# Final stage of the second feed-forward product: the last token tile's accumulator split over two PSUM banks, and one output quarter moved to the tensor and scalar engines

A Trainium2 kernel in Tile, reviewed for correctness before it was run.

## The reference

~~~python
import math
import jax, jax.numpy as jnp
from jax import lax
import numpy as np
D_MODEL = 2048
BATCH = 1
SEQ = 256
DEPTH = 1
GRID_W = 64
WIN_H = 8
WIN_W = 16
Q_BLOCK = 128
HEAD_DIM = 128
NA_WIDTH = D_MODEL // 2
NA_HEADS = NA_WIDTH // HEAD_DIM
SSM_WIDTH = D_MODEL // 4
SSM_CH = 16
SSM_GROUPS = SSM_WIDTH // SSM_CH
SSM_STATE = 64
MEM_WIDTH = D_MODEL // 4
MEM_HEADS = 4
MEM_HEAD_DIM = MEM_WIDTH // MEM_HEADS
N_MEM = 256
MIX_WIDTH = NA_WIDTH + SSM_WIDTH + MEM_WIDTH
IN_WIDTH = 3 * NA_WIDTH + SSM_WIDTH + MEM_WIDTH
D_FF = 4 * D_MODEL
EPS = 1e-6
DT_MIN = 1e-3
DT_MAX = 1e-1
LAM_RE_MAX = -1e-4
kernel_name = "hybrid_natten_s5_memory_block"
def rmsnorm(x, g):
    xf = x.astype(jnp.float32)
    y = xf * lax.rsqrt(jnp.mean(xf * xf, axis=-1, keepdims=True) + EPS)
    return (y * g.astype(jnp.float32)).astype(x.dtype)
def neighbourhood_tables(S):
    rows = S // GRID_W
    kh = min(WIN_H, rows)
    kw = min(WIN_W, GRID_W)
    t = jnp.arange(S, dtype=jnp.int32)
    r = t // GRID_W
    c = t % GRID_W
    rs = jnp.clip(r - kh // 2, 0, rows - kh)
    cs = jnp.clip(c - kw // 2, 0, GRID_W - kw)
    kr = rs[:, None, None] + jnp.arange(kh, dtype=jnp.int32)[None, :, None]
    kc = cs[:, None, None] + jnp.arange(kw, dtype=jnp.int32)[None, None, :]
    nbr = (kr * GRID_W + kc).reshape(S, kh * kw)
    off = ((kr - r[:, None, None] + WIN_H - 1) * (2 * WIN_W - 1)
           + (kc - c[:, None, None] + WIN_W - 1)).reshape(S, kh * kw)
    return nbr, off
def neighbourhood_attention(q, k, v, rpb):
    B, S, H, Dh = q.shape
    nbr, off = neighbourhood_tables(S)
    nk = nbr.shape[1]
    nb = S // Q_BLOCK
    rpb_flat = rpb.reshape(H, -1).astype(jnp.float32)
    scale = Dh ** -0.5
    qb = q.reshape(B, nb, Q_BLOCK, H, Dh).transpose(1, 0, 2, 3, 4)
    def block(args):
        q_blk, idx, bidx = args
        k_g = k[:, idx]
        v_g = v[:, idx]
        s = jnp.einsum('bqhd,bqkhd->bhqk', q_blk, k_g,
                       preferred_element_type=jnp.float32) * scale + rpb_flat[:, bidx][None]
        p = jax.nn.softmax(s, axis=-1).astype(v.dtype)
        return jnp.einsum('bhqk,bqkhd->bqhd', p, v_g)
    out = lax.map(block, (qb, nbr.reshape(nb, Q_BLOCK, nk), off.reshape(nb, Q_BLOCK, nk)))
    return out.transpose(1, 0, 2, 3, 4).reshape(B, S, H * Dh)
def s5_direction(u, lam_re, lam_im, log_dt, b_re, b_im, c_re, c_im, reverse):
    lam = lax.complex(jnp.minimum(lam_re.astype(jnp.float32), LAM_RE_MAX),
                      lam_im.astype(jnp.float32))
    dt = jnp.exp(log_dt.astype(jnp.float32))[:, None]
    lam_bar = jnp.exp(lam * dt)
    b = lax.complex(b_re.astype(jnp.float32), b_im.astype(jnp.float32))
    b_bar = ((lam_bar - 1.0) / lam)[..., None] * b
    bu = jnp.einsum('bsgc,gpc->bsgp', u.astype(jnp.complex64), b_bar)
    a = jnp.broadcast_to(lam_bar, bu.shape)
    def combine(e1, e2):
        a1, x1 = e1
        a2, x2 = e2
        return a1 * a2, a2 * x1 + x2
    _, h = lax.associative_scan(combine, (a, bu), axis=1, reverse=reverse)
    c = lax.complex(c_re.astype(jnp.float32), c_im.astype(jnp.float32))
    return jnp.einsum('bsgp,gcp->bsgc', h, c).real
def s5_mixer(u_flat, lam_re, lam_im, log_dt, b_re, b_im, c_re, c_im, d, w_glu, b_glu):
    B, S, _ = u_flat.shape
    u = u_flat.reshape(B, S, SSM_GROUPS, SSM_CH).astype(jnp.float32)
    y_f = s5_direction(u, lam_re[0], lam_im[0], log_dt[0], b_re[0], b_im[0], c_re[0], c_im[0], False)
    y_b = s5_direction(u, lam_re[1], lam_im[1], log_dt[1], b_re[1], b_im[1], c_re[1], c_im[1], True)
    y = (y_f + y_b + d.astype(jnp.float32) * u).reshape(B, S, SSM_WIDTH)
    y = jax.nn.gelu(y)
    y = y * jax.nn.sigmoid(y @ w_glu.astype(jnp.float32) + b_glu.astype(jnp.float32))
    return y.astype(u_flat.dtype)
def memory_cross_attention(q_flat, mem, mem_norm, w_mem_kv):
    B, S, _ = q_flat.shape
    q = q_flat.reshape(B, S, MEM_HEADS, MEM_HEAD_DIM)
    kv = rmsnorm(mem, mem_norm) @ w_mem_kv
    M = kv.shape[1]
    k, v = jnp.split(kv, 2, axis=-1)
    k = k.reshape(B, M, MEM_HEADS, MEM_HEAD_DIM)
    v = v.reshape(B, M, MEM_HEADS, MEM_HEAD_DIM)
    s = jnp.einsum('bshd,bmhd->bhsm', q, k, preferred_element_type=jnp.float32) * MEM_HEAD_DIM ** -0.5
    p = jax.nn.softmax(s, axis=-1).astype(v.dtype)
    return jnp.einsum('bhsm,bmhd->bshd', p, v).reshape(B, S, MEM_WIDTH)
def setup_inputs(seed: int = 0) -> dict:
    key = jax.random.key(seed)
    ks = jax.random.split(key, 32)
    L = DEPTH
    f32 = jnp.float32
    def dense(k, shape, fan_in):
        return jax.random.normal(k, shape, f32) * fan_in ** -0.5
    def gain(k, shape):
        return 1.0 + 0.02 * jax.random.normal(k, shape, f32)
    n = jnp.arange(SSM_STATE, dtype=f32)
    G, P, Cg = SSM_GROUPS, SSM_STATE, SSM_CH
    return {
        "x": jax.random.normal(ks[0], (BATCH, SEQ, D_MODEL), f32),
        "mem": jax.random.normal(ks[1], (BATCH, N_MEM, D_MODEL), f32),
        "norm_mix_pre": gain(ks[2], (L, D_MODEL)),
        "w_in": dense(ks[3], (L, D_MODEL, IN_WIDTH), D_MODEL),
        "na_rpb": 0.02 * jax.random.normal(ks[4], (L, NA_HEADS, 2 * WIN_H - 1, 2 * WIN_W - 1), f32),
        "ssm_lam_re": -0.5 + 0.01 * jax.random.normal(ks[5], (L, 2, G, P), f32),
        "ssm_lam_im": math.pi * n + 0.01 * jax.random.normal(ks[6], (L, 2, G, P), f32),
        "ssm_log_dt": jax.random.uniform(ks[7], (L, 2, G), f32, math.log(DT_MIN), math.log(DT_MAX)),
        "ssm_b_re": dense(ks[8], (L, 2, G, P, Cg), 2 * Cg),
        "ssm_b_im": dense(ks[9], (L, 2, G, P, Cg), 2 * Cg),
        "ssm_c_re": dense(ks[10], (L, 2, G, Cg, P), 2 * P),
        "ssm_c_im": dense(ks[11], (L, 2, G, Cg, P), 2 * P),
        "ssm_d": jax.random.normal(ks[12], (L, G, Cg), f32),
        "w_glu": dense(ks[13], (L, SSM_WIDTH, SSM_WIDTH), SSM_WIDTH),
        "b_glu": 0.01 * jax.random.normal(ks[14], (L, SSM_WIDTH), f32),
        "mem_norm": gain(ks[15], (L, D_MODEL)),
        "w_mem_kv": dense(ks[16], (L, D_MODEL, 2 * MEM_WIDTH), D_MODEL),
        "out_norm_na": gain(ks[17], (L, NA_WIDTH)),
        "out_norm_ssm": gain(ks[18], (L, SSM_WIDTH)),
        "out_norm_mem": gain(ks[19], (L, MEM_WIDTH)),
        "w_out": dense(ks[20], (L, MIX_WIDTH, D_MODEL), MIX_WIDTH),
        "norm_mix_post": gain(ks[21], (L, D_MODEL)),
        "norm_mlp_pre": gain(ks[22], (L, D_MODEL)),
        "w_ff1": dense(ks[23], (L, D_MODEL, D_FF), D_MODEL),
        "w_ff2": dense(ks[24], (L, D_FF, D_MODEL), D_FF),
        "norm_mlp_post": gain(ks[25], (L, D_MODEL)),
    }
def reference(x, mem, norm_mix_pre, w_in, na_rpb, ssm_lam_re, ssm_lam_im, ssm_log_dt,
              ssm_b_re, ssm_b_im, ssm_c_re, ssm_c_im, ssm_d, w_glu, b_glu, mem_norm,
              w_mem_kv, out_norm_na, out_norm_ssm, out_norm_mem, w_out, norm_mix_post,
              norm_mlp_pre, w_ff1, w_ff2, norm_mlp_post):
    B, S, _ = x.shape
    for l in range(DEPTH):
        h = rmsnorm(x, norm_mix_pre[l])
        proj = h @ w_in[l]
        q_na, k_na, v_na, u_ssm, q_mem = jnp.split(
            proj, [NA_WIDTH, 2 * NA_WIDTH, 3 * NA_WIDTH, 3 * NA_WIDTH + SSM_WIDTH], axis=-1)
        hs = (B, S, NA_HEADS, HEAD_DIM)
        y_na = neighbourhood_attention(q_na.reshape(hs), k_na.reshape(hs), v_na.reshape(hs), na_rpb[l])
        y_ssm = s5_mixer(u_ssm, ssm_lam_re[l], ssm_lam_im[l], ssm_log_dt[l], ssm_b_re[l], ssm_b_im[l],
                         ssm_c_re[l], ssm_c_im[l], ssm_d[l], w_glu[l], b_glu[l])
        y_mem = memory_cross_attention(q_mem, mem, mem_norm[l], w_mem_kv[l])
        y = jnp.concatenate([rmsnorm(y_na, out_norm_na[l]),
                             rmsnorm(y_ssm, out_norm_ssm[l]),
                             rmsnorm(y_mem, out_norm_mem[l])], axis=-1)
        x = x + rmsnorm(y @ w_out[l], norm_mix_post[l])
        h = rmsnorm(x, norm_mlp_pre[l])
        f = jnp.square(jax.nn.relu(h @ w_ff1[l])) @ w_ff2[l]
        x = x + rmsnorm(f, norm_mlp_post[l])
    return x
_first_inputs = setup_inputs
def setup_inputs(seed=0):
    import zlib
    import numpy as np
    out = dict(_first_inputs(seed))
    spreads = {}
    factors = {}
    for name, (base, spread) in spreads.items():
        noise = np.random.default_rng([zlib.crc32(name.encode()), seed]).standard_normal(out[name].shape)
        drawn = base * np.exp(spread * noise) if base else spread * noise
        out[name] = __import__('jax').numpy.asarray(drawn.astype(out[name].dtype))
    for name, factor in factors.items():
        out[name] = (out[name] * factor).astype(out[name].dtype)
    return out
_narrow_inputs = setup_inputs
def setup_inputs(seed=0):
    out = dict(_narrow_inputs(seed))
    wider = {'norm_mix_pre': 3.01,
     'na_rpb': 6.47,
     'ssm_lam_re': 12.0,
     'b_glu': 12.0,
     'mem_norm': 5.88,
     'out_norm_na': 6.17,
     'out_norm_ssm': 8.79,
     'out_norm_mem': 9.28,
     'norm_mix_post': 4.21,
     'norm_mlp_pre': 4.79,
     'norm_mlp_post': 5.35}
    for name, times in wider.items():
        mean = out[name].mean()
        out[name] = (mean + times * (out[name] - mean)).astype(out[name].dtype)
    return out
_drawn_inputs = setup_inputs
def setup_inputs(seed=0):
    import zlib
    import numpy as np
    out = dict(_drawn_inputs(seed))
    spreads = {}
    factors = {'ssm_lam_re': 200.0,
     'b_glu': 3.443,
     'ssm_lam_im': 37.344,
     'ssm_log_dt': 38.776,
     'ssm_b_re': 51.688,
     'ssm_b_im': 50.768,
     'ssm_c_re': 51.672,
     'ssm_c_im': 51.4}
    for name, (base, spread) in spreads.items():
        noise = np.random.default_rng([zlib.crc32(name.encode()), seed]).standard_normal(out[name].shape)
        drawn = base * np.exp(spread * noise) if base else spread * noise
        out[name] = __import__('jax').numpy.asarray(drawn.astype(out[name].dtype))
    for name, factor in factors.items():
        out[name] = (out[name] * factor).astype(out[name].dtype)
    return out
~~~

## The kernel before

This version passed the check below.

Parts that the change does not touch are left out, as marked.

~~~python
import math
from contextlib import ExitStack
import numpy as np
import concourse.bass as bass
import concourse.tile as tile
from concourse import mybir
from concourse._compat import with_exitstack
from concourse.masks import make_identity
F32 = mybir.dt.float32
F32R = mybir.dt.float32r
I32 = mybir.dt.int32
AF = mybir.ActivationFunctionType
ALU = mybir.AluOpType
AX = mybir.AxisListType
PSUM = bass.MemoryType.PSUM
S = 256
D = 2048
KT = D // 128
DFF = 4 * D
GRID_W = 64
WIN_H = 8
WIN_W = 16
NAH = 8
MEMH = 4
EPS = 1e-6
LAM_RE_MAX = -1e-4
NB = S // 4
LEV = 6
SCALE = 128 ** -0.5
MASKED = -3.0e38
CH = 8
G1 = 6
HALF = DFF // 2 // 128
LASTK = 12
MARGIN = 200.0
MARGIN1 = 1200.0
SH_V = 1e9
SH_G = 500.0
BACK_V, BACK_G, BACK_A, BACK_TREE = 2600.0, 4000.0, 3000.0, 1700.0
WARM0, WARM1 = 7, 10
SUM_LAG = 5000.0
LAM_BACK = 900.0
GLU_AT = 2
V_PRE, V_MEM, V_NA, V_SSM, V_MO, V_POST, V_MLP, V_BGLU, V_D, NV = 0, 16, 32, 40, 44, 48, 64, 80, 84, 88
# ... lines 45 to 87 left out
def hybrid_kernel(ctx: ExitStack, tc: tile.TileContext, A: dict, out: bass.AP, dbg=None):
# ... lines 89 to 134 left out
    V, G, ACT, PE = (Engine(e, r) for e, r in zip("VGAE", (nc.vector, nc.gpsimd, nc.scalar, nc.tensor)))
    const = ctx.enter_context(tc.tile_pool(name="const", bufs=1))
    wpool = ctx.enter_context(tc.tile_pool(name="wpool", bufs=3))
    small = ctx.enter_context(tc.tile_pool(name="small", bufs=4))
    ps = ctx.enter_context(tc.tile_pool(name="ps", bufs=1, space=PSUM))
    def acc():
        return ps.tile([128, 512], F32, name="acc", tag="bank", bufs=6)
    def att():
        return ps.tile([128, 512], F32, name="att", tag="bank", bufs=6)
    def big():
        return ps.tile([128, 1024], F32, name="big", tag="big", bufs=1)
    def tt(eng, o, a, b, op):
        eng.tensor_tensor(o, a, b, op=op)
    def stt(o, a, s, b, op0, op1):
        V.scalar_tensor_tensor(o, a, s, b, op0=op0, op1=op1)
    def ts(o, a, s1, op0, s2=None, op1=None, eng=None):
        if op1 is None:
            (eng or V).tensor_scalar(o, a, s1, None, op0=op0)
        else:
            (eng or V).tensor_scalar(o, a, s1, s2, op0=op0, op1=op1)
    def act(o, i, f=AF.Copy, **kw):
        ACT.activation(o, i, f, **kw)
    def split_task(h, l, src, g):
# ... lines 158 to 163 left out
    BD2 = const.tile([128, 2, 6, 128], F32, name="BD2")
    V.memset(BD2.rearrange("p a b c -> p (a b c)"), 0.0)
    BD = BD2[:, 0]
    vecs = const.tile([128, NV], F32, name="vecs")
    nc.scalar.dma_start(vecs, A["vecs"])
    dummy = small.tile([128, 2], F32, name="dummy", bufs=1)
    act(dummy, BD[:, 0, 0:2], AF.Exp)
    lam = const.tile([128, 3, 32], F32, name="lam")
# ... lines 172 to 176 left out
    ident = const.tile([128, 128], F32, name="ident")
    make_identity(nc, ident)
    ones = const.tile([128, 2], F32, name="ones")
    G.memset(ones, 1.0)
    mhalf = const.tile([128, 2], F32, name="mhalf")
    G.memset(mhalf, -0.5)
    pmask = const.tile([128, 2], F32, name="pmask")
# ... lines 184 to 187 left out
    BACK = dict(V=BACK_V, G=BACK_G, A=BACK_A, v=BACK_TREE)
# ... lines 189 to 233 left out
    NCHUNK = wsrc.shape[0]
    AHEAD, PREF = 2, 3
# ... lines 236 to 248 left out
    def w_dma(upto):
        while W.nd <= min(upto, NCHUNK - 1):
# ... lines 251 to 253 left out
            W.raw[c] = wpool.tile([128, CH * 128], F32, name="wraw", tag="wraw", bufs=3)
# ... lines 255 to 257 left out
    def conv_high(c):
# ... lines 259 to 262 left out
        W.con[c] = tuple((hold[0] if keep else wpool).tile([128, CH * 128], F32R, name=n, tag=n, bufs=keep or 3)
# ... lines 264 to 296 left out
    def mm3(o, wh, wl, xh, xl, start, stop):
        PE.matmul(o, wh, xh, start=start, stop=False, skip_group_check=True)
        PE.matmul(o, wh, xl, start=False, stop=False, skip_group_check=True)
        PE.matmul(o, wl, xh, start=False, stop=stop, skip_group_check=True)
    def mm_tok(o, fh, fl, wh, wl, start, stop):
        PE.matmul(o, fh, wh, start=start, stop=False, skip_group_check=True)
        PE.matmul(o, fh, wl, start=False, stop=False, skip_group_check=True)
        PE.matmul(o, fl, wh, start=False, stop=stop, skip_group_check=True)
    def rms(srcs, inv, name, bank=att, bcast=True, root=None, copy=True):
        v = small.tile([128, 2], F32, name="rv", tag="rv")
# ... lines 307 to 316 left out
        r = const.tile([128, 2], F32, name="rs_" + name)
# ... lines 318 to 329 left out
        b = const.tile([128, 256], F32, name="rb_" + name, tag="rb", bufs=3)
# ... lines 331 to 339 left out
    def rsqrt(r, v):
        h = small.tile([128, 2], I32, name="rh", tag="rh")
        y = small.tile([128, 2], F32, name="ry", tag="ry")
        t = small.tile([128, 2], F32, name="rt", tag="rt")
# ... lines 344 to 350 left out
    def rsqrt_pool(r, v):
        n = v.shape[1]
        y = small.tile([128, 2], F32, name="ry", tag="ry")[:, 0:n]
        t = small.tile([128, 2], F32, name="rt", tag="rt")[:, 0:n]
# ... lines 355 to 360 left out
    a1 = A1.enter_context(tc.tile_pool(name="a1", bufs=1, side="left"))
    a2 = A2.enter_context(tc.tile_pool(name="a2", bufs=1, side="right"))
    xH = a1.tile([128, KT, 256], F32R, name="xH", tag="x16", bufs=2)
    xL = a1.tile([128, KT, 256], F32R, name="xL", tag="x16", bufs=2)
    xst, mst = {}, {}
    sums = {}
    def x_in(k0, k1):
        q = k0 // 8
        if q not in xst:
            xst[q] = a2.tile([128, 8, 256], F32, name="xst", tag="AB", bufs=2)
        nc.sync.dma_start(xst[q][:, k0 - 8 * q:k1 - 8 * q, :], A["xT"][:, k0:k1, :])
    def m_in(q):
        mst[q] = a1.tile([128, 4, 256], F32, name="mst", tag="xst", bufs=2)
        nc.sync.dma_start(mst[q], A["memT"][:, 4 * q:4 * q + 4, :])
    def sumsq(name, src, eng=None, **kw):
        if name not in sums:
            sums[name] = a1.tile([128, 256], F32, name="sum_" + name, tag="sums", bufs=2)
            act(sums[name], src, AF.Square, **kw)
            return
        q = a1.tile([128, 256], F32, name="sq", tag="sq", bufs=2)
# ... lines 381 to 386 left out
    TOK = D // 2
    def tok_in(name, i):
        tokst[name, i] = a1.tile([128, TOK], F32, name="tokst", tag="v", bufs=2)
        t, h = i // 2, i % 2
        nc.sync.dma_start(tokst[name, i], A[name][:, t, h * TOK:(h + 1) * TOK])
    def tok_sum(name, i):
        if name not in part:
            part[name] = small.tile([128, 2, 2], F32, name="part_" + name, bufs=1)
# ... lines 395 to 398 left out
    def m_prep(k):
        src = mst[k // 4][:, k % 4, :]
        m = a1.tile([128, 2, 256], F32R, name="memS", tag="asb", bufs=4)
# ... lines 402 to 420 left out
    def t32(name):
        return const.tile([128, 32], F32, name=name)
    lr, th, lbr, lbi, cfr, cfi = (t32(n) for n in ("lr", "th", "lbr", "lbi", "cfr", "cfi"))
    pw = a2.tile([128, LEV, 3, 32], F32, name="pw")
    def s32(name):
        return small.tile([128, 32], F32, name=name, tag=name, bufs=1)
    def gs(eng, o, a, s1, op0, s2=None, op1=None):
        if s2 is None and eng is G:
            s2, op1 = 0.0, add
# ... lines 430 to 449 left out
    def exp32(o, x):
        t, n, r = s32("et"), s32("ek"), s32("er")
        ni = small.tile([128, 32], I32, name="eni", tag="eni", bufs=1)
# ... lines 453 to 459 left out
    def lam_list():
        LR, LI, LD = lam[:, 0, :], lam[:, 1, :], lam[:, 2, :]
# ... lines 462 to 533 left out
    uT = a2.tile([128, 4, 256], F32, name="uT")
    U4 = a2.tile([128, 16, NB], F32, name="U4")
    wx = a2.tile([128, 8, 4, 2, 16], F32, name="wx")
    V.memset(wx.rearrange("p n l j b -> p (n l j b)"), 0.0)
    loaded = {}
    def load_b(ut):
        W0[ut] = a2.tile([128, 2, 2, 4, 2, 16], F32, name="W0", tag="W0", bufs=2)
# ... lines 541 to 543 left out
    def prep_b(ut):
        yield from until(lambda: ut in loaded and clk["E"] > loaded[ut][1])
        raw = loaded[ut][0]
        w = a2.tile([128, 2, 2, 4, 4, 16], F32, name="W", tag="W", bufs=1)
        par = a2.tile([128, 4, 2, 2, 4], F32, name="par", tag="par", bufs=1)
# ... lines 549 to 552 left out
        for l in range(4):
# ... lines 554 to 558 left out
            t = a2.tile([128, 2, 2, 4, 16], F32, name="pt", tag="pt", bufs=1)
# ... lines 560 to 568 left out
        if ut % 2 == 0:
            XS[ut // 2] = a2.tile([128, 2, 16, NB], F32, name="XS", tag="AB", bufs=2)
        for d in range(2):
# ... lines 572 to 575 left out
            wt = a2.tile([128, 2, 4, 128], F32, name="W1T", tag="W1T", bufs=2)
# ... lines 577 to 584 left out
    def incr(ut, d, wt, t0):
        yield from until(lambda: ssm_done and clk["E"] > t0 and (d == 0 or (ut, 0) in xs_part))
        p = att()
        X = p.rearrange("p (c q m) -> p c q m", c=2, q=4)
# ... lines 589 to 597 left out
    CCs = [a2.tile([128, 64, 32], F32, name="CC", tag=f"CC{i}") for i in range(2)]
    for t in CCs:
        G.memset(t.rearrange("p n b -> p (n b)"), 0.0)
    def prep_c(ut):
        cw = a2.tile([128, 4, 2, 8, 16], F32, name="Cw", tag="ps" if ut < 2 else "W", bufs=1)
# ... lines 603 to 606 left out
        for l in range(1, 4):
            C, L = cw[:, l - 1], cw[:, l]
            t = a2.tile([128, 2, 8, 16], F32, name="pt", tag="pt", bufs=1)
# ... lines 610 to 620 left out
    def k0(ut):
# ... lines 622 to 630 left out
        BD = BD2[:, ut % 2]
        for q in range(4):
            r = slice(32 * q, 32 * q + 32)
            for j in range(2):
                act(BD[r, 0:6, 32 * q + 16 * j:32 * q + 16 * j + 16],
                    p[r, 0:192].rearrange("p (a b) -> p a b", a=6)[:, :, 16 * j:16 * j + 16], AF.Copy,
                    scale=pmask[r, j:j + 1])
        yield
    def tree(g):
        X = XS[g]
        cols = slice(16 * g, 16 * g + 16)
        for up, l in [(1, l) for l in range(LEV)] + [(0, l) for l in range(LEV - 2, -1, -1)]:
            h = 1 << l
# ... lines 644 to 646 left out
            t = a2.tile([128, 2, 16, NB // 2], F32, name="ps", tag="ps", bufs=1)[:, :, :, 0:n]
            tt(V, t, src[:, ::-1], pw[:, l, 0:2, cols][:, :, :, None].to_broadcast([128, 2, 16, n]), mult)
            yield True
            tt(V, dst, dst, t, add)
            yield True
            tt(V, t, src, pw[:, l, 2, cols][:, None, :, None].to_broadcast([128, 2, 16, n]), mult)
            yield True
            tt(V, dst, dst, t, add)
            yield True
        yield from done("V")
    yg = uT
    yHL = {}
    def ssm_out(ut):
        p = att()
        BD = BD2[:, ut % 2]
        for n, (m, i, k, o) in enumerate(((0, 0, 3, 0), (3, 1, 3, 1), (1, 0, 2, 1), (4, 2, 2, 1), (2, 0, 1, 2),
                                          (5, 3, 1, 1))):
            for q in range(4 if k == 1 else 1):
                r, pos = (slice(32 * q, 32 * q + 32), dict(tile_position=(0, 32 * q))) if k == 1 else (slice(0, 128), {})
                PE.matmul(p[r, o * NB:(o + k) * NB], BD[:, m, r], uT[:, ut, i * NB:(i + k) * NB], start=(n == 0),
                          stop=False, skip_group_check=True, **pos)
        H = XS[ut // 2]
        for i in range(4):
            for d in range(2):
                l = (i + 1) % 4 if d == 0 else (4 - i) % 4
                for c in range(2):
                    for q in range(4):
# ... lines 674 to 678 left out
                        n = NB - 1 if l else NB
                        PE.matmul(p[32 * q:32 * q + 32, i * NB + o0:i * NB + o0 + n], CC[ut][:, l, c, 4 * d + q, :],
                                  h, start=False, stop=(i == 3 and d == 1 and c == 1), skip_group_check=True,
                                  tile_position=(0, 32 * q))
        y = yg[:, ut, :]
        t = a2.tile([128, 256], F32, name="gt", tag="gt", bufs=1)
        stt(y, y, col(V_D, ut), p[:, 0:256], mult, add)
        out_done.add(ut)
        yield
        act(t, y, AF.Square)
        yield
        ts(t, t, 0.044715, mult, 1.0, add, eng=G)
        tt(G, t, t, y, mult)
        yield
        act(t, t, AF.Tanh, scale=math.sqrt(2.0 / math.pi))
        yield
        stt(yg[:, ut, :], t, 1.0, y, add, mult)
        if dbg:
            dbg(f"y{ut}", y)
# ... lines 698 to 708 left out
    def c_task():
        yield from until(lambda: lam_done)
        for ut in range(4):
            yield from until(lambda: ut < 2 or ut - 2 in out_done and (3, 1) in xs_part)
            yield from prep_c(ut)
            prepc.add(ut)
    def tree_task():
        for g in range(2):
            yield from until(lambda: pw_done and (2 * g + 1, 1) in xs_part and len(prepc) >= 2)
            yield from tree(g)
            trees.add(g)
    def k0_task():
        for ut in range(4):
            yield from until(lambda: ut in prepc and ut in w0_done and (ut < 2 or ut - 2 in out_done))
            yield from k0(ut)
            k0s.add(ut)
            if ut < 2:
                load_b(ut + 2)
    def ssm_task():
        for ut in range(4):
            yield from until(lambda: ut // 2 in trees and ut in k0s)
            yield from ssm_out(ut)
        yield from ssm_fin()
    def ssm_fin():
        yHL["H"] = a2.tile([128, 4, 256], F32R, name="yH", tag="AB", bufs=2)
        yHL["L"] = a2.tile([128, 4, 256], F32R, name="yL", tag="AB", bufs=2)
        half = const.tile([128, 1], F32, name="half")
# ... lines 736 to 738 left out
    def att_task(qk, vt, bias, hl, name, gcol):
        q, k = qk[:, 0, :], qk[:, 1, :]
        p = att()
        for t in range(2):
            PE.matmul(p[:, t * 256:(t + 1) * 256], q[:, t * 128:(t + 1) * 128], k, start=True, stop=True,
                      skip_group_check=True)
        P = a1.tile([128, 2, 256], F32, name="P", tag="asb", bufs=4)
        Pf = P.rearrange("p a b -> p (a b)")
        if bias is None:
            ts(Pf, p, -SCALE, mult)
        else:
            stt(Pf, p, -SCALE, bias.rearrange("p a b -> p (a b)"), mult, sub)
        mn = small.tile([128, 2], F32, name="mn", tag="mn")
        sm = small.tile([128, 2], F32, name="sm", tag="sm")
        V.tensor_reduce(mn, P, axis=AX.X, op=ALU.min)
        for t in range(2):
            act(P[:, t, :], P[:, t, :], AF.Exp, bias=mn[:, t:t + 1], scale=-1.0, accum_out=sm[:, t:t + 1])
        yield
        V.reciprocal(sm, sm)
        yield
        for t in range(2):
            act(P[:, t, :], P[:, t, :], AF.Copy, scale=sm[:, t:t + 1])
        yield
        p = att()
        for kt in range(2):
            for t in range(2):
                PE.transpose(p[:, kt * 256 + t * 128:kt * 256 + (t + 1) * 128], P[:, t, kt * 128:(kt + 1) * 128],
                             ident)
        PT = a1.tile([128, 2, 256], F32, name="PT", tag="asb", bufs=4)
        act(PT.rearrange("p a b -> p (a b)"), p)
        yield
        p = att()
        for kt in range(2):
            PE.matmul(p[:, 0:256], vt[:, kt, :], PT[:, kt, :], start=(kt == 0), stop=(kt == 1),
                      skip_group_check=True)
        if gcol is None:
            act(hl, p[:, 0:256])
        else:
            act(hl[0], p[:, 0:256], AF.Copy, scale=gcol)
        sumsq(name, p[:, 0:256])
        yield
        if gcol is not None:
            stt(hl[1], p[:, 0:256], gcol, hl[0].bitcast(F32), mult, sub)
            yield
    for ut in range(2):
# ... lines 784 to 791 left out
    def rx_task():
        st_rx["t"], st_rx["b"] = yield from rms(part["xt"], 1.0 / D, "x")
    pu = big()
    pq = [att(), att()]
    def g0out(o):
        return pu[:, o * 256:(o + 1) * 256] if o < 4 else pq[(o - 4) // 2][:, (o % 2) * 256:(o % 2) * 256 + 256]
    for k in range(KT):
        if k == 13:
            rx = spawn(rx_task(), pri=1)
        for o in range(8):
            wh, wl = take(1)
            mm3(g0out(o), wh, wl, xH[:, k, :], xL[:, k, :], start=(k == 0 and o % 2 == 0), stop=(k == KT - 1))
    qkm = a1.tile([128, MEMH, 2, 256], F32, name="qkm")
    drain(rx)
# ... lines 806 to 824 left out
    def rm_task():
        st_rx["mt"], st_rx["mb"] = yield from rms(part["mt"], 1.0 / D, "m")
    pk = [acc(), acc()]
    pv = [acc(), acc()]
    def mem_k(k):
        for o in range(4):
            wh, wl = take(1)
            m = memS[k]
            mm3(pk[o // 2][:, (o % 2) * 256:(o % 2) * 256 + 256], wh, wl, m[:, 0, :], m[:, 1, :],
                start=(k == 0 and o % 2 == 0), stop=(k == KT - 1))
    def mem_v(k):
        wh, wl = take(4)
        m = memS[k]
        for t in range(2):
            s = slice(t * 128, (t + 1) * 128)
            mm_tok(pv[t], m[:, 0, s], m[:, 1, s], wh, wl, start=(k == 0), stop=(k == KT - 1))
    for k in range(KT):
        if k == 12:
# ... lines 843 to 850 left out
    drain(rm)
    pool_share[0] = True
    mixm = a1.tile([128, 2, MEMH, 256], F32R, name="mixm", tag="mix")
    yna = a1.tile([128, NAH, 256], F32, name="yna")
    rsX, rbX = st_rx["t"], st_rx["b"]
    memt = []
    vm = a1.tile([128, 2, 512], F32, name="v", tag="v", bufs=2)
# ... lines 858 to 860 left out
    for t in range(2):
        act(vm[:, t, :], pv[t], AF.Copy, scale=st_rx["mt"][:, t:t + 1])
    def mem_task():
        for h in range(MEMH):
            yield from att_task(qkm[:, h], vm[:, :, h * 128:(h + 1) * 128], None, (mixm[:, 0, h, :], mixm[:, 1, h, :]),
                                "mo", col(V_MO, h))
        yield from after(SUM_LAG)
        st_rx["mo"], _ = yield from rms([sums["mo"]], 1.0 / 512, "mo", bcast=False)
    mt = spawn(mem_task(), pri=1, after="V")
    naT = []
    biasT = {}
    def load_bias(h):
        biasT[h] = a1.tile([128, 2, 256], F32, name="bias", tag="xst", bufs=2)
        nc.sync.dma_start(biasT[h], A["bias"][h])
    for g in range(2):
        pv2 = [acc(), acc()]
        for k in range(KT):
            wh, wl = take(4)
            for t in range(2):
                s = slice(t * 128, (t + 1) * 128)
                mm_tok(pv2[t], xH[:, k, s], xL[:, k, s], wh, wl, start=(k == 0), stop=(k == KT - 1))
        vt = a1.tile([128, 2, 512], F32, name="v", tag="v", bufs=2)
        for t in range(2):
            act(vt[:, t, :], pv2[t], AF.Copy, scale=rsX[:, t:t + 1])
        for h in range(4 * g, 4 * g + 4):
            load_bias(h)
            pp = acc()
            for j in range(2):
                for k in range(KT):
# ... lines 890 to 892 left out
            qk = a1.tile([128, 2, 256], F32, name="qk", tag="qk", bufs=2)
# ... lines 894 to 898 left out
    acc1 = a1.tile([128, 2, D], F32, name="acc1", tag="x16", bufs=2)
    mixn = a1.tile([128, 2, NAH, 256], F32R, name="mixn", tag="x16", bufs=2)
# ... lines 901 to 904 left out
    def na_rms():
        yield from wait_for(nf)
        yield from after(SUM_LAG)
        st_rx["na"], _ = yield from rms([sums["na"]], 1.0 / 1024, "na", bcast=False)
    nf = spawn(na_fin(), pri=1)
    nr = spawn(na_rms(), pri=1)
    def out_group(mh, ml, n):
        po = [acc(), acc()]
        for k in range(n):
            wh, wl = take(4)
            for t in range(2):
                s = slice(t * 128, (t + 1) * 128)
                mm_tok(po[t], mh[:, k, s], ml[:, k, s], wh, wl, start=(k == 0), stop=(k == n - 1))
        return po
    def quarter(o):
        return slice(o * 512, (o + 1) * 512)
    for o in range(4):
        po = out_group(mixm[:, 0], mixm[:, 1], 4)
        for t in range(2):
            act(acc1[:, t, quarter(o)], po[t], AF.Copy, scale=st_rx["mo"][:, t:t + 1])
    drain(nf)
    mixs = {}
    def glu():
        yH, yL = yHL["H"], yHL["L"]
        pz = [acc(), acc()]
        for o in range(4):
            for k in range(4):
                wh, wl = take(1)
                mm3(pz[o // 2][:, (o % 2) * 256:(o % 2) * 256 + 256], wh, wl, yH[:, k, :], yL[:, k, :],
                    start=(k == 0), stop=(k == 3))
        def fin():
            hb = const.tile([128, 4], F32, name="hb")
            ts(hb, vecs[:, V_BGLU:V_BGLU + 4], 0.5, mult)
            g4 = const.tile([128, 4], F32, name="g4")
            ts(g4, vecs[:, V_SSM:V_SSM + 4], 0.25, mult)
            m = a1.tile([128, 2, 4, 256], F32R, name="mixs", tag="mix")
            mixs["H"], mixs["L"] = m[:, 0], m[:, 1]
            for o in range(4):
                t = a2.tile([128, 256], F32, name="gt", tag="gt", bufs=1)
                act(t, pz[o // 2][:, (o % 2) * 256:(o % 2) * 256 + 256], AF.Tanh, bias=hb[:, o:o + 1], scale=0.5)
                stt(yg[:, o, :], t, 1.0, yg[:, o, :], add, mult)
                sumsq("s", yg[:, o, :], scale=0.25)
                split(mixs["H"][:, o, :], mixs["L"][:, o, :], yg[:, o, :], g4[:, o:o + 1])
                yield True
            yield
            st_rx["s"], _ = yield from rms([sums["s"]], 1.0 / 512, "s", bcast=False)
            if dbg:
                dbg("ys", yg.rearrange("p a b -> p (a b)"))
        return spawn(fin(), pri=0)
    def post1(o, po):
        yield from wait_for(nr)
        for t in range(2):
            a = acc1[:, t, quarter(o)]
            stt(a, po[t], st_rx["na"][:, t:t + 1], a, mult, add)
        yield
    gl = None
# ... lines 961 to 971 left out
    x1 = X1.enter_context(tc.tile_pool(name="xp", bufs=1, side="right")).tile([128, 2, D], F32, name="x1")
    def load_x1(o, t):
        nc.sync.dma_start(x1[:, t, quarter(o)], A["xt"][:, t, quarter(o)])
    for i in range(8):
        if i < 2:
            load_x1(0, i)
        else:
            at(before_dma, W.nd + i - 2, load_x1, i // 2, i % 2)
    pool_share[0] = False
    s1 = small.tile([128, 2, 4], F32, name="s1", bufs=1)
    gpost = {}
    def load_post(o):
        gpost[o] = a1.tile([128, 512], F32, name="gpost", tag="xst", bufs=2)
        nc.sync.dma_start(gpost[o], A["post"][:, quarter(o)].to_broadcast([128, 512]))
    for o in range(2):
        load_post(o)
    r1, v1 = (small.tile([128, 2], F32, name=n, bufs=1) for n in ("r1", "v1"))
    def evac2(t, c, p):
        a = acc1[:, t, c]
        stt(a, p, st_rx["s"][:, t:t + 1], a, mult, add)
    def square2(t, c, total):
        a = acc1[:, t, c]
        q = a1.tile([128, 512], F32, name="sq2", tag="asb", bufs=4)[:, c.start % 512:(c.stop - 1) % 512 + 1]
        act(q, a, AF.Square, accum_out=total)
    def post2(o, po):
        for t in range(2):
            evac2(t, quarter(o), po[t])
        yield
        for t in range(2):
            square2(t, quarter(o), s1[:, t, o:o + 1])
            a = acc1[:, t, quarter(o)]
            tt(G, a, a, gpost[o], mult)
# ... lines 1004 to 1007 left out
    for o in range(3):
        po = out_group(mixs["H"], mixs["L"], 4)
        pt.append(spawn(post2(o, po), 1))
    W.cap = W.cur + 2
    ws = [take(4) for _ in range(4)]
    sx = small.tile([128, 1], F32, name="sx", bufs=1)
    parts = ((0, slice(1536, 2048), s1[:, 0, 3:4]), (1, slice(1536, 1792), s1[:, 1, 3:4]), (1, slice(1792, 2048), sx))
    pl = []
    for t, c, _ in parts:
        p = acc()
        s = slice(t * 128, (t + 1) * 128)
        b = slice(c.start - 1536, c.stop - 1536)
        for k, (wh, wl) in enumerate(ws):
            mm_tok(p[:, b], mixs["H"][:, k, s], mixs["L"][:, k, s], wh[:, b], wl[:, b], start=(k == 0), stop=(k == 3))
        pl.append(p[:, b])
    for g in pt:
        drain(g)
    keep_warm(acc(), WARM1)
    for (t, c, total), p in zip(parts, pl):
        evac2(t, c, p)
        square2(t, c, total)
    first = W.nv
    conv_high(first)
    V.tensor_reduce(v1, s1, axis=AX.X, op=add)
    ts(v1, v1, 1.0 / D, mult, EPS, add)
    stt(v1[:, 1:2], sx, 1.0 / D, v1[:, 1:2], mult, add)
    rsqrt_pool(r1, v1)
    B = ExitStack()
    bp = B.enter_context(tc.tile_pool(name="bp", bufs=1, side="right"))
    hs = bp.tile([128, KT, 2, 256], F32R, name="hs")
    hT = {}
    def x1_part(c):
        for t in range(2):
            if c.stop <= 256:
                stt(x1[:, t, c], acc1[:, t, c], r1[:, t:t + 1], x1[:, t, c], mult, add)
            else:
                if c.start >= 1536:
                    stt(acc1[:, t, c], acc1[:, t, c], r1[:, t:t + 1], gpost[3][:, c.start - 1536:c.stop - 1536], mult, mult)
                else:
                    act(acc1[:, t, c], acc1[:, t, c], AF.Copy, scale=r1[:, t:t + 1])
                tt(G, x1[:, t, c], x1[:, t, c], acc1[:, t, c], add)
    def h_turn(k):
        p = att()
        for t in range(2):
            PE.transpose(p[:, t * 128:(t + 1) * 128], x1[:, t, k * 128:(k + 1) * 128], ident)
        hT[k] = p
    def h_high(k):
        act(hs[:, k, 0, :], hT[k][:, 0:256], AF.Copy, scale=col(V_MLP, k))
    def h_low(k):
        stt(hs[:, k, 1, :], hT[k][:, 0:256], col(V_MLP, k), hs[:, k, 0, :].bitcast(F32), mult, sub)
    def h_prep(k):
        h_turn(k)
        h_high(k)
        h_low(k)
    def ff1(p, wh, wl, k, start, stop):
        PE.matmul(p[:, 0:512], wh, hs[:, k].rearrange("p a b -> p (a b)"), start=start, stop=False,
                  skip_group_check=True)
        PE.matmul(p[:, 256:512], wl, hs[:, k, 0, :], start=False, stop=stop, skip_group_check=True)
    x1_part(slice(0, 128))
    h_turn(0)
    h_high(0)
    x1_part(slice(128, 256))
    h_turn(1)
    h_high(1)
    conv_low(first)
    W.nv += 1
    h_low(0)
    x1_part(slice(256, 512))
    h_low(1)
    W.cap = NCHUNK
    w_conv(first + 1)
    clk["E"] = max(clk["E"], W.end[first])
    pg = [acc() for _ in range(4)]
    pb = big()
    pg += [pb[:, 0:512], pb[:, 512:1024]]
    for k in range(KT):
        if 0 < k < KT - 2:
            h_prep(k + 2)
        low = []
        for o in range(G1):
            wh, wl = take(1)
            if k == 0:
                PE.matmul(pg[o][:, 0:256], wh, hs[:, k, 0, :], start=True, stop=False, skip_group_check=True)
                low.append((wh, wl))
            else:
                ff1(pg[o], wh, wl, k, False, k == KT - 1)
        for i in range(2):
            for o, w in enumerate(low):
                PE.matmul(pg[o][:, 256:512], w[1 - i], hs[:, k, i, :], start=False, stop=False, skip_group_check=True)
        if k == 0:
            h_prep(2)
        if k < 6:
            x1_part(slice(256 * k + 512, 256 * k + 768))
    A1.close()
    C = ExitStack()
    cp = C.enter_context(tc.tile_pool(name="cp", bufs=1, side="left"))
    fH = cp.tile([128, HALF, 256], F32R, name="fH", tag="fH")
    fL = cp.tile([128, HALF, 256], F32R, name="fL", tag="fL")
    facc = cp.tile([128, 2, D], F32, name="facc")
    g3t = {}
    def load_g3(o):
        g3t[o] = cp.tile([128, 512], F32, name="g3", tag="g3", bufs=2)
        nc.sync.dma_start(g3t[o], A["g3"][:, o * 512:(o + 1) * 512].to_broadcast([128, 512]))
    fs = small.tile([128, 2, 4], F32, name="fs", bufs=1)
    def f_evac(p, o):
        r, f = (cp.tile([128, 512], F32, name=n, tag=n, bufs=2)[:, 0:256] for n in ("fr", "ff"))
        act(r, p[:, 0:256])
        tt(V, r, r, p[:, 256:512], add)
        stt(f, r, 0.0, r, ALU.max, mult)
        yield
        act(fH[:, o, :], f)
        tt(V, fL[:, o, :], f, fH[:, o, :].bitcast(F32), sub)
    def g1_evac():
        for o in range(G1):
            yield from f_evac(pg[o], o)
            yield
    s3 = small.tile([128, 2, 4], F32, name="s3", bufs=1)
    def x1_task():
        for o in range(4):
            for t in range(2):
                q = cp.tile([128, 512], F32, name="ff", tag="ff", bufs=2)
                act(q, x1[:, t, quarter(o)], AF.Square, accum_out=s3[:, t, o:o + 1])
            yield
        V.tensor_reduce(vb, s3, axis=AX.X, op=add)
        ts(vb, vb, 1.0 / D, mult, EPS, add)
        rsqrt_pool(rt, vb)
    rt, r22, r24, vb, v, y, tn, r = (small.tile([128, 2], F32, name=n, bufs=1)
                                 for n in ("rt2", "r22", "r24", "vb", "fv", "fy", "ft", "fr2"))
    def fin_pre():
        load_g3(3)
        tt(V, r22, rt, rt, mult)
        stt(r24, r22, 1.0 / D, r22, mult, mult)
        V.tensor_reduce(vb, fs[:, :, 0:3], axis=AX.X, op=add)
        tt(V, vb, vb, r24, mult)
        ts(vb, vb, EPS, add)
    def fin(t, p):
        s = slice(t, t + 1)
        f, q = (cp.tile([128, 512], F32, name=n, tag=n, bufs=2) for n in ("fr", "ff"))
        act(q, p, AF.Square, accum_out=fs[:, t, 3:4])
        stt(v[:, s], fs[:, t, 3:4], r24[:, s], vb[:, s], mult, add)
        tt(V, f, p, g3t[3], mult)
        tt(G, y[:, s], v[:, s], mhalf[:, s], ALU.pow)
        tt(V, tn[:, s], y[:, s], y[:, s], mult)
        stt(tn[:, s], tn[:, s], -0.5, v[:, s], mult, mult)
        tt(G, y[:, s], y[:, s], r22[:, s], mult)
        stt(r[:, s], tn[:, s], 1.5, y[:, s], add, mult)
        for o in range(4):
            c = slice(o * 512, (o + 1) * 512)
            stt(facc[:, t, c], facc[:, t, c] if o < 3 else f, r[:, s], x1[:, t, c], mult, add)
            nc.sync.dma_start(out[t, :, c], facc[:, t, c])
    fe = []
    ge = spawn(g1_evac(), 2)
    for half in range(2):
        o0 = G1 if half == 0 else 0
        for o in range(o0, HALF):
            if half == 0 and o == o0 + 10:
                drain(ge)
            if len(fe) > 1:
                drain(fe[-2])
            pp = acc()
            for k in range(KT):
                wh, wl = take(1)
                ff1(pp, wh, wl, k, k == 0, k == KT - 1)
            fe.append(spawn(f_evac(pp, o), 1))
        drain(fe[-1])
        if half == 0:
            xt = spawn(x1_task(), 3, "VA")
        else:
            drain(xt)
            B.close()
            E = ExitStack()
            hold.append(E.enter_context(tc.tile_pool(name="hp", bufs=1, side="right")))
        for o in range(4):
            if o < 3:
                po = [acc(), acc()]
            else:
                if half == 0:
                    plast = [big()[:, 0:512], acc()]
                else:
                    fin_pre()
                po = plast
            held = {}
            s0, s1 = o < 3 or half == 0, o < 3 or half == 1
            for k in range(HALF):
                wh, wl = take(4)
                for t in range(2):
                    if t == 1 and half == 1 and o == 3 and k >= HALF - LASTK:
                        held[k] = wh, wl
                        continue
                    s = slice(t * 128, (t + 1) * 128)
                    mm_tok(po[t], fH[:, k, s], fL[:, k, s], wh, wl, start=(s0 and k == 0), stop=(s1 and k == HALF - 1))
            c = slice(o * 512, (o + 1) * 512)
            if half == 1 and o < 3:
                load_g3(o)
            if held:
                fin(0, po[0])
                for k, (wh, wl) in held.items():
                    mm_tok(po[1], fH[:, k, 128:256], fL[:, k, 128:256], wh, wl, start=False, stop=(k == HALF - 1))
                fin(1, po[1])
            if o < 3:
                for t in range(2):
                    if half == 0:
                        act(facc[:, t, c], po[t])
                    else:
                        tt(V, facc[:, t, c], po[t], facc[:, t, c], add)
                        q = cp.tile([128, 512], F32, name="ff", tag="ff", bufs=2)
                        act(q, facc[:, t, c], AF.Square, accum_out=fs[:, t, o:o + 1])
                        tt(G, facc[:, t, c], facc[:, t, c], g3t[o][:, :], mult)
        if half == 0:
            fH = cp.tile([128, HALF, 256], F32R, name="fH", tag="fH")
            fL = cp.tile([128, HALF, 256], F32R, name="fL", tag="fL")
    E.close()
    X1.close()
    C.close()
PERM = np.concatenate([np.arange(i, S, 4) for i in range(4)])
def arrange(inputs):
    I = {k: np.asarray(v) for k, v in inputs.items()}
    f = lambda n: I[n][0]
    def fmajor(a):
        return np.ascontiguousarray(a.T.reshape(KT, 128, a.shape[0]).transpose(1, 0, 2))
    def cols(v):
        return v.reshape(-1, 128).T
    A = {}
    A["w"] = stream({n: f(n) for n in ("w_in", "w_mem_kv", "w_glu", "w_out", "w_ff1", "w_ff2")})
    A["xT"] = fmajor(I["x"][0][PERM])
    A["memT"] = fmajor(I["mem"][0])
    A["vecs"] = np.ascontiguousarray(np.concatenate(
        [cols(f(n)) for n in ("norm_mix_pre", "mem_norm", "out_norm_na", "out_norm_ssm", "out_norm_mem",
                              "norm_mix_post", "norm_mlp_pre", "b_glu")] + [cols(f("ssm_d").reshape(-1))], axis=1))
    A["xt"] = np.ascontiguousarray(I["x"][0][PERM].reshape(2, 128, D).transpose(1, 0, 2))
    A["mt"] = np.ascontiguousarray(I["mem"][0].reshape(2, 128, D).transpose(1, 0, 2))
    A["post"] = np.ascontiguousarray(f("norm_mix_post").reshape(1, D))
    A["g3"] = np.ascontiguousarray(f("norm_mlp_post").reshape(1, D))
    def per_state(v):
        return v.reshape(2, 4, 4, 2, 64).transpose(3, 4, 1, 0, 2).reshape(128, 32)
    ldt = np.broadcast_to(f("ssm_log_dt")[:, :, None], (2, 32, 64))
    A["lam"] = np.ascontiguousarray(np.stack([per_state(f("ssm_lam_re")), per_state(f("ssm_lam_im")), per_state(ldt)],
                                             axis=1))
    def blocks(re, im, axis):
        return np.stack([a.reshape(2, 4, 4, 2, 64, 16).transpose(3, 4, 1, 0, 2, 5).reshape(128, 4, 2, 4, 16)
                         for a in (re, im)], axis=axis)
    A["b"] = np.ascontiguousarray(blocks(f("ssm_b_re"), f("ssm_b_im"), 3).reshape(128, 4, 256))
    c = blocks(f("ssm_c_re").transpose(0, 1, 3, 2), f("ssm_c_im").transpose(0, 1, 3, 2), 2).reshape(128, 4, 2, 8, 16)
    A["c"] = np.ascontiguousarray(c)
    rows = S // GRID_W
    kh, kw = min(WIN_H, rows), WIN_W
    t = np.arange(S)
    r, c = t // GRID_W, t % GRID_W
    r0, c0 = np.clip(r - kh // 2, 0, rows - kh), np.clip(c - kw // 2, 0, GRID_W - kw)
    inside = ((r[None] >= r0[:, None]) & (r[None] < r0[:, None] + kh)
# ... lines 1258 to 1261 left out
    b = b[:, PERM][:, :, PERM].reshape(NAH, 2, 128, S).transpose(0, 2, 1, 3)
    A["bias"] = np.ascontiguousarray(b.astype(np.float32, copy=False))
    return A
def kernel(**inputs):
    import concourse.bacc as bacc
    from concourse.bass_utils import run_bass_kernel_spmd
    arrays = {f"in_{k}_dram": v for k, v in arrange(inputs).items()}
    nc = bacc.Bacc("TRN2", target_bir_lowering=False, num_devices=1)
    A = {k[3:-5]: nc.dram_tensor(k, v.shape, mybir.dt.from_np(v.dtype), kind="ExternalInput").ap()
         for k, v in arrays.items()}
    out = nc.dram_tensor("out_0_dram", (2, 128, D), F32, kind="ExternalOutput").ap()
    with tile.TileContext(nc) as tc:
# ... lines 1274 to 1278 left out
~~~

## The change

The change shortens the tail after the last matmul. The last quarter of token tile 1 is accumulated as two 256-column groups in separate banks, so the square sum and gain multiply of the first half run while the second half is still being multiplied. Once the normalising factor `r` is known, output quarter 0 of tile 1 is formed on the tensor engine as `ident·x1 + diag(r)·facc`. The scalar engine copies it out while the vector engine handles the other three quarters.

~~~diff
--- before.py
+++ after.py
@@ -1139,23 +1139,39 @@
         stt(r24, r22, 1.0 / D, r22, mult, mult)
         V.tensor_reduce(vb, fs[:, :, 0:3], axis=AX.X, op=add)
         tt(V, vb, vb, r24, mult)
         ts(vb, vb, EPS, add)
-    def fin(t, p):
+    def fin_half(t, p, c, f, q):
+        s = slice(t, t + 1)
+        act(q[:, c], p, AF.Square, accum_out=fs[:, t, 3:4])
+        stt(v[:, s], fs[:, t, 3:4], r24[:, s], vb[:, s] if c.start == 0 else v[:, s], mult, add)
+        tt(V, f[:, c], p, g3t[3][:, c], mult)
+    def fin(t, ps):
         s = slice(t, t + 1)
         f, q = (cp.tile([128, 512], F32, name=n, tag=n, bufs=2) for n in ("fr", "ff"))
-        act(q, p, AF.Square, accum_out=fs[:, t, 3:4])
-        stt(v[:, s], fs[:, t, 3:4], r24[:, s], vb[:, s], mult, add)
-        tt(V, f, p, g3t[3], mult)
+        for a, b, p in ps:
+            fin_half(t, p, slice(a, b), f, q)
         tt(G, y[:, s], v[:, s], mhalf[:, s], ALU.pow)
         tt(V, tn[:, s], y[:, s], y[:, s], mult)
         stt(tn[:, s], tn[:, s], -0.5, v[:, s], mult, mult)
         tt(G, y[:, s], y[:, s], r22[:, s], mult)
         stt(r[:, s], tn[:, s], 1.5, y[:, s], add, mult)
-        for o in range(4):
+        if t == 1:
+            c = slice(0, 512)
+            pz = acc()
+            PE.matmul(pz, ident, x1[:, t, c], start=True, stop=False, skip_group_check=True)
+            dg = cp.tile([128, 512], F32, name="ff", tag="ff", bufs=2)
+            act(dg[:, 0:128], ident, AF.Copy, scale=r[:, s])
+            PE.matmul(pz, dg[:, 0:128], facc[:, t, c], start=False, stop=True, skip_group_check=True)
+        for o in range(t, 4):
             c = slice(o * 512, (o + 1) * 512)
             stt(facc[:, t, c], facc[:, t, c] if o < 3 else f, r[:, s], x1[:, t, c], mult, add)
             nc.sync.dma_start(out[t, :, c], facc[:, t, c])
+            if t == 1 and o == 2:
+                c = slice(0, 512)
+                z = cp.tile([128, 512], F32, name="fr", tag="fr", bufs=2)
+                act(z, pz)
+                nc.sync.dma_start(out[t, :, c], z)
     fe = []
     ge = spawn(g1_evac(), 2)
     for half in range(2):
         o0 = G1 if half == 0 else 0
@@ -1178,12 +1194,13 @@
             E = ExitStack()
             hold.append(E.enter_context(tc.tile_pool(name="hp", bufs=1, side="right")))
         for o in range(4):
             if o < 3:
-                po = [acc(), acc()]
+                po = [[(0, 512, acc())], [(0, 512, acc())]]
             else:
                 if half == 0:
-                    plast = [big()[:, 0:512], acc()]
+                    pb = big()
+                    plast = [[(0, 512, pb[:, 0:512])], [(0, 256, acc()[:, 0:256]), (256, 512, pb[:, 512:768])]]
                 else:
                     fin_pre()
                 po = plast
             held = {}
@@ -1194,23 +1211,27 @@
                     if t == 1 and half == 1 and o == 3 and k >= HALF - LASTK:
                         held[k] = wh, wl
                         continue
                     s = slice(t * 128, (t + 1) * 128)
-                    mm_tok(po[t], fH[:, k, s], fL[:, k, s], wh, wl, start=(s0 and k == 0), stop=(s1 and k == HALF - 1))
+                    for a, b, p in po[t]:
+                        mm_tok(p, fH[:, k, s], fL[:, k, s], wh[:, a:b], wl[:, a:b], start=(s0 and k == 0),
+                               stop=(s1 and k == HALF - 1))
             c = slice(o * 512, (o + 1) * 512)
             if half == 1 and o < 3:
                 load_g3(o)
             if held:
                 fin(0, po[0])
-                for k, (wh, wl) in held.items():
-                    mm_tok(po[1], fH[:, k, 128:256], fL[:, k, 128:256], wh, wl, start=False, stop=(k == HALF - 1))
+                for a, b, p in po[1]:
+                    for k, (wh, wl) in held.items():
+                        mm_tok(p, fH[:, k, 128:256], fL[:, k, 128:256], wh[:, a:b], wl[:, a:b], start=False,
+                               stop=(k == HALF - 1))
                 fin(1, po[1])
             if o < 3:
                 for t in range(2):
                     if half == 0:
-                        act(facc[:, t, c], po[t])
+                        act(facc[:, t, c], po[t][0][2])
                     else:
-                        tt(V, facc[:, t, c], po[t], facc[:, t, c], add)
+                        tt(V, facc[:, t, c], po[t][0][2], facc[:, t, c], add)
                         q = cp.tile([128, 512], F32, name="ff", tag="ff", bufs=2)
                         act(q, facc[:, t, c], AF.Square, accum_out=fs[:, t, o:o + 1])
                         tt(G, facc[:, t, c], facc[:, t, c], g3t[o][:, :], mult)
         if half == 0:
~~~

## The check

The check is the build for the chip, then a run in the instruction-level simulator with its race detector on. The run must end, and the outputs must be finite and agree with the reference within bounds. The ways it can end:

A. it passes
B. a data race: two accesses to the same memory (SBUF, PSUM or DRAM) that nothing orders, a PSUM bank conflict among them
C. a semaphore race: a wait that different increments can meet, or an increment or clear that is not ordered with a wait and can change what the wait sees
D. deadlock or hang: instructions wait on each other for ever, whether the build finds the cycle, the simulator stops, or the run times out
E. NaN or inf turns up in an output or on the way
F. wrong values: finite, but they differ from the reference by more than the check allows
G. a read of memory that was never written or still holds another tile's data, or an access out of bounds
H. the build refuses the kernel: no space, an operand or instruction that the hardware rules do not allow, or a check of the builder such as low-precision accumulation
I. the chip stops the program with an error

## The review, before the run

**PSUM groups of the last quarter.** Tile 0 keeps `pb[:, 0:512]`, bank 0 of `big`. Tile 1 has `acc()[:, 0:256]` and `pb[:, 512:768]`, which is the start of bank 1 of `big`. Each of these three banks holds exactly one open group.
- `start=(s0 and k == 0)` is true only in half 0, so each bank's written-bits are cleared once. Half 1 then adds to set bits.
- No `start` falls on a bank that holds another live partial sum. The PSUM page of the Trainium skill says such a clear covers the whole 2 KiB bank.
- The held loop runs all twelve `k` for one column range, then all twelve for the other. Each range ends at `k == HALF - 1`. Every `k` is therefore counted once per range.

**Held weights.** `held` is now walked twice. In the old version all twelve pairs already had to stay live, because tile 0 used every one of them before the held loop began. A second walk only delays the release. No later chunk needs the slots.

**Bank conflicts.** While `fin(0)` reads bank 0 of `big`, the tensor engine writes the `acc` bank and bank 1 of `big`. While the first `fin_half` of tile 1 reads the `acc` bank, the tensor engine writes bank 1 of `big`. These are different banks. ScalarE and VectorE do read the same bank in `fin_half`, as they did before, and Tile orders them.

**Slot counts.**
- Tag `bank` has six slots. At the tail, `plast` holds one, the finished `po` tiles drain, and `pz` takes one.
- Tag `fr` (2) is written in the order `f0`, `f1`, `z`. `z` waits for the last read of `f0`, which is the `o == 3` `stt` of `fin(0)`. That depends on nothing in `fin(1)`.
- Tag `ff` (2) is written `q0`, `q1`, `dg`. The `q` tiles are only scratch outputs of the square, so `q0` is free long before `dg`.
- There is no cycle. Tags and sizes are unchanged, so there is no new SBUF.

**Sum of squares.** Both halves write `accum_out=fs[:, t, 3:4]`, so the second overwrites the first. Between them `stt(v[:, s], fs..., r24, ...)` consumes the value, and Tile orders the rewrite after that read. The first call uses `vb` (`c.start == 0`) and the second uses `v`. Hence v = vb + r24·s1 + r24·s2, which equals the old result. That `accum_out` overwrites is supported by `sm` in `att_task`, which is never zeroed. Tile 0 has one piece starting at 0, so it takes the old path.

**Quarter 0 on the tensor engine.** `dg[:, 0:128]` is ident scaled per partition by `r`, so it is diagonal, and its transpose is itself. The result is `x1 + r·facc`, the same as the `stt` form. `facc[:, 1, 0:512]` already carries `g3` from half 1, `o == 0`. Only the written 128 columns of `dg` are read. All operands are F32, the moving width is 512, and the output fills one bank. Zeros times finite entries introduce no NaN. Plain F32 matmuls are already trusted in `att_task`, so precision should hold.

**Output coverage.** `range(t, 4)` gives 0–3 for tile 0 and 1–3 for tile 1. The `z` store under `o == 2` supplies the missing quarter. Each DRAM region is written once.

**Names and shapes.** The parameter `ps` of `fin` shadows the pool only locally, and `acc()` uses its own closure. `pb` is rebound after its earlier slices went into `pg` and were drained. The consumers for `o < 3` now read `po[t][0][2]`. Slices such as `wh[:, a:b]` follow the pattern already used for `parts`.

**Least trusted place.** This is the fp32 `pz` pair with its 512-wide moving operand and the late `acc()` slot. The documented moving limit is 512 for all dtypes, and the slot count closes the rest.

Chances: A 0.91, B 0.02, C 0.01, D 0.02, E 0.005, F 0.015, G 0.005, H 0.01, I 0.005.

Forecast: A

## The result

The version passed the check. It also gave the right result on a Trainium2 chip.

## Why

The passing run and the chip run show that the whole kernel gave right results on the inputs that were run. No variant with a part left out is shown, so the reasons below come from the code and the skill pages. Every "would have" below is not run.

**Two halves in two banks.** Tile 1 of the last quarter accumulates into `acc()[:, 0:256]` and `pb[:, 512:768]`. The second slice starts at byte 2048 of `big`, which is its second bank. The old version held `big` across half 1 too and left that bank unused.
- `start=(s0 and k == 0)` is true once per range, in half 0. In half 1 `s0` is False for `o == 3`, so the sums carry on.
- The Trainium skill's page "PSUM — Partial Sum Buffer" says that a starting matmul clears the written-bits of its whole bank.
- Had both ranges lain in one bank, the start of the second range at `k == 0` would have cleared the bits of the first. The next matmul of the first range, at `k == 1`, would then have overwritten its `k == 0` products.
- Separate banks also let `fin_half` read the first range without sharing a bank with the second range's matmuls.

**The held matmuls.** Both ranges walk all of `held`, and each ends at `k == HALF - 1`. Tile 0 uses all twelve weight pairs before the held loop begins, so all twelve were already live together in the old version. The second walk needs no extra slot.

**The square sum.** Both halves write `fs[:, t, 3:4]`. The `stt` of the first half reads it before the second `act` writes it, and Tile keeps that order.
- `vb[:, s] if c.start == 0 else v[:, s]` makes the second half add to the first, giving vb + r24·(s1 + s2).
- With `vb` in both halves, s1 would have been lost. If columns weigh alike, that is about an eighth of the mean square, and `r` would come out about 7% high.

**Quarter 0 of tile 1.** The first `pz` matmul, with `start=True`, places `x1`. The second, with `start=False`, adds diag(r)·`facc`.
- `dg[:, 0:128]` is diagonal, so the transpose that the matmul implies changes nothing.
- `facc[:, 1, 0:512]` got its gain in half 1 at `o == 0`. `range(t, 4)` starts at 1 for this tile, so no later `stt` writes it.
- A start flag on the second matmul would have dropped `x1`.
- The `z` store replaces the skipped one, so each output region is stored once.

**Slots and order of work.** At the tail, in code order, tag `fr` is written by `f` of `fin(0)`, then `f` of `fin(1)`, then `z`. With two slots, `z` can reuse the first, whose last reader is the `o == 3` `stt` of `fin(0)`. `dg` can likewise reuse the slot of the first `q`, which nobody reads.
- `pz` needs one of the six `bank` slots. One is held by `plast`, and the others carry tiles evacuated in code before `fin(1)`.
- The chain runs from `r` to `dg`, the second `pz` matmul, `z`, and the store. No vector instruction waits for `z`, so the chain has no way back.

**Not settled.** The results do not show how far the outputs lie from the bounds, how the plain F32 product rounds, or whether the tail became shorter. The bodies of `take` and `conv_high` are largely left out, so the argument about weight slots rests on the old version having passed.

## On a chip

The simulator pass alone would leave open how the chip rounds the plain F32 products of `pz`. Two engines meeting in one PSUM bank is something the check's race detector looks for; the PSUM page says that the chip does not arbitrate such a meeting but raises an error, and that colliding reads mostly get wrong data. The reported chip run was right, so neither spoiled the result of that run; how the products round is still not shown. Nothing shown covers other inputs or repeated runs.

## The review in hindsight

The forecast of A was right. The deciding steps were the bank count and the sum of squares. The review placed the three open groups in three banks and noted that `start=(s0 and k == 0)` is true only in half 0. It then worked out "v = vb + r24·s1 + r24·s2, which equals the old result."

It also closed two places where the change could have stalled. The second walk over `held` needs no more live weights than before. `z` takes the slot of `f0`, whose last reader does not depend on `fin(1)`.

One step was thin. On F32 precision it said only that such matmuls "are already trusted in `att_task`", which is an argument from use and gives no error size. The named least trusted place, the `pz` pair, held.

## What to carry to other kernels

When an accumulator is split so that one part can be read early, check that each part has its own PSUM bank and that the start flag fires once per bank, since a starting matmul clears the bits of the whole bank in the quadrants it writes. When a reduction is split with it, check that the second piece adds to the first and that a shared accumulator cell is read before it is rewritten. When one output piece moves to another engine, check that the old path skips it, that nothing overwrites its inputs, and that every output region is stored once.
